# A change to a kernel

A Trainium2 kernel in raw Bass. Each change is traced through the code before it is run; then its result is given, and at the end why.

## The inputs

From the reference program:

~~~python
D_MODEL = 1024
BATCH = 1
SEQ = 1024
DEPTH = 2
DEC_BATCH = 8
DEC_SEQ = 1
PAST_LEN = 1024
PAGE_SIZE = 128
N_EVEN = (DEPTH + 1) // 2
N_ODD = DEPTH // 2
DH_A = 64
H_A = (D_MODEL // 2) // DH_A
H_IDX = 8
D_IDX = 64
TOPK_MAX = 256
QBLK = 128
NUM_BUCKETS = 32
MAX_DISTANCE = 128
H_R = 4
DV_R = (D_MODEL // 2) // H_R
DK_R = DV_R // 2
RET_CHUNK = 128
ROPE_BASE = 10000.0
D_INNER = 2 * D_MODEL
P_SSM = 64
NH_SSM = D_INNER // P_SSM
G_SSM = 8
HPG = NH_SSM // G_SSM
N_STATE = 128
CONV_W = 4
CONV_DIM = D_INNER + 2 * G_SSM * N_STATE
SSD_CHUNK = 128
D_FF = 4 * D_MODEL
EPS = 1e-6
EVEN_SIZES = (H_A * DH_A, H_A * DH_A, H_A * DH_A, H_IDX * D_IDX, D_IDX, H_IDX,
              H_R * DK_R, H_R * DK_R, H_R * DV_R, H_R * DV_R)
EVEN_IN = sum(EVEN_SIZES)
EVEN_OUT = H_A * DH_A + H_R * DV_R
ODD_SIZES = (D_INNER, CONV_DIM, NH_SSM)
ODD_IN = sum(ODD_SIZES)
kernel_name = 'dsa_retention_ssd_hybrid_step'
~~~

The reference program's inputs, by name, type and shape:

~~~text
x_prompt: float32 [1, 1024, 1024]
x_sample: float32 [8, 1, 1024]
cache_k: float32 [1, 80, 128, 8, 64]
cache_v: float32 [1, 80, 128, 8, 64]
cache_idx_k: float32 [1, 80, 128, 64]
state_ret: float32 [1, 8, 4, 64, 128]
state_conv: float32 [1, 8, 3, 4096]
state_ssm: float32 [1, 8, 32, 64, 128]
page_table: int32 [8, 8]
rel_bias: float32 [32, 8]
norm_mix: float32 [2, 1024]
norm_mlp: float32 [2, 1024]
norm_final: float32 [1024]
w_in_even: float32 [1, 1024, 3656]
w_out_even: float32 [1, 1024, 1024]
w_in_odd: float32 [1, 1024, 6176]
conv_w: float32 [1, 4, 4096]
conv_b: float32 [1, 4096]
dt_bias: float32 [1, 32]
a_log: float32 [1, 32]
d_skip: float32 [1, 32]
ssm_norm: float32 [1, 2048]
w_out_odd: float32 [1, 2048, 1024]
w_up: float32 [2, 1024, 4096]
w_down: float32 [2, 4096, 1024]
~~~

## The kernel

This version passes the check below. Parts that the changes do not touch are left out, as marked.

~~~python
from contextlib import ExitStack, contextmanager
import numpy as np
import concourse.bass as bass
from concourse import mybir
F32 = mybir.dt.float32
F32R = mybir.dt.float32r
I32 = mybir.dt.int32
BF16 = mybir.dt.bfloat16
U8 = mybir.dt.uint8
ALU = mybir.AluOpType
ACT = mybir.ActivationFunctionType
AX_X = mybir.AxisListType.X
P = 128
D_MODEL = 1024
KT = D_MODEL // P
SEQ = 1024
NBLK = SEQ // P
NS = 8
TOK = SEQ + NS
# ... lines 20 to 23 left out
DH = 64
# ... lines 25 to 29 left out
DKR = 64
DVR = 128
D_INNER = 2048
PS = 64
NH = 32
G = 8
HPG = NH // G
NST = 128
CW = 4
# ... lines 39 to 45 left out
    def __init__(self, sem, count=0):
        self.sem, self.count, self.reg = sem, count, None
    def value(self):
        return self.count if self.reg is None else self.reg + self.count
    def up(self, ins, by=1):
# ... lines 51 to 117 left out
        self.psum = ctx.enter_context(nc.psum_tensor("psum", [P, 8, 512], F32))
        self.ident = self.take("ident_sb", [P, P])
        self.upto = self.take("upto_sb", [P, P])
        self.ones = self.take("ones_sb", [P, P])
        self.gains = self.take("gains_sb", [P, 5, KT])
        self.eps = self.take("eps_sb", [P, 1])
# ... lines 124 to 142 left out
    def sem(self, name):
        self.names += 1
        sem = self.nc.alloc_semaphore(name=f"{name}_{self.names}")
        self.stage_sems.append(sem)
        return sem
# ... lines 148 to 151 left out
    def hold(self, eng):
        eng.sem_inc(self.s_held[eng.engine], 1)
    def tally(self, name):
        return Tally(self.sem(name))
    def take(self, name, shape, dt=F32):
        n = 2 if dt == BF16 else 4
        for s in shape[1:]:
            n *= s
        self.names += 1
        t = self.nc.alloc_sbuf_tensor_at(f"{name}_{self.names}", shape, dt, offset=self.top)
        self.top += (n + 31) // 32 * 32
        assert self.top <= self.end, (name, self.top, self.end)
        return t
    def bank(self, n, rows=P, cols=512):
        return self.psum[0:rows, n, 0:cols]
    def load_weights(self, sp, u, par, src, width=P, held=False):
# ... lines 168 to 211 left out
    def tile(self, par, t, rows=P):
# ... lines 213 to 228 left out
    B.x_base = B.top
    B.x = B.take("x_sb", [P, KT, TOK])
# ... lines 231 to 320 left out
    B.top = x_end
# ... lines 322 to 324 left out
    def __init__(self, B, gain, width=P, keep=None):
        self.B, self.gain, self.width, self.keep = B, gain, width, keep
# ... lines 327 to 329 left out
        self.rstd = B.take("rstd_sb", [P, TOK])
        B.top = mark
        self.s_rstd, self.s_tmp, self.s_high, self.s_low = (B.sem(n) for n in ("rstd", "normed", "normed_high", "normed_low"))
# ... lines 333 to 344 left out
        B, nc = self.B, self.B.nc
# ... lines 346 to 357 left out
        B, nc = self.B, self.B.nc
# ... lines 359 to 372 left out
        B, nc = self.B, self.B.nc
# ... lines 374 to 388 left out
        B, nc = self.B, self.B.nc
# ... lines 390 to 392 left out
        self.B, self.gain = B, gain
        self.high, self.low = pair if pair else (None, None)
        mark = B.top
        B.top = B.fold_base
        self.sq = B.take("square_sb", [P, TOK])
        self.acc = B.take("square_total_sb", [P, TOK])
        self.rstd = B.take("rstd_sb", [P, TOK])
        B.top = mark
# ... lines 401 to 404 left out
        B, nc = self.B, self.B.nc
# ... lines 406 to 419 left out
        B = self.B
        dve.wait_ge(self.s_high, k + 1)
        B.nc.vector.scalar_tensor_tensor(out=self.low[:, k, :], in0=B.x[:, k, :], scalar=B.gains[:, self.gain, k:k + 1],
                                         in1=self.high[:, k, :].bitcast(F32), op0=ALU.mult,
                                         op1=ALU.subtract).then_inc(self.s_low, 1)
    def first_unit(self, pe, u, width=P):
        B, nc = self.B, self.B.nc
# ... lines 427 to 443 left out
        B, nc = self.B, self.B.nc
# ... lines 445 to 452 left out
        B, nc = self.B, self.B.nc
# ... lines 454 to 463 left out
    def __init__(self, B, layer, norm, pair, U0, after=None):
        self.B, self.norm, self.U0, self.after = B, norm, U0, after
# ... lines 466 to 477 left out
        B = self.B
# ... lines 479 to 489 left out
        B, last = self.B, self.GROUPS - 1
# ... lines 491 to 499 left out
        B, norm, last = self.B, self.norm, self.GROUPS - 1
# ... lines 501 to 535 left out
        B, nc, last = self.B, self.B.nc, self.GROUPS - 1
# ... lines 537 to 583 left out
        B, nc, last = self.B, self.B.nc, self.GROUPS - 1
# ... lines 585 to 619 left out
        self.B, self.fold = B, fold
        mark = B.top
        B.top = B.act_base
        self.rows = B.take("y_rows_sb", [P, NBLK + 1, D_MODEL])
        self.gain = B.take("final_gain_rows_sb", [P, D_MODEL])
        self.rstd = B.take("row_rstd_sb", [P, NBLK + 1])
        B.top = mark
# ... lines 627 to 629 left out
        B, nc = self.B, self.B.nc
# ... lines 631 to 639 left out
    def finish(self, pe):
        B, nc, fold = self.B, self.B.nc, self.fold
        pe.wait_ge(fold.s_sq, KT)
        pe.wait_ge(fold.s_acc, KT - 2)
        for blk in range(NBLK + 1):
            rows = P if blk < NBLK else NS
            c = slice(blk * P, blk * P + rows)
            nc.tensor.matmul(B.psum[0:rows, 2, blk:blk + 1], fold.acc[:, c], B.ones[:, 0:1], start=True, stop=False)
            ins = nc.tensor.matmul(B.psum[0:rows, 2, blk:blk + 1], fold.sq[:, c], B.ones[:, 0:1], start=False, stop=True)
        ins.then_inc(self.s_sum, 1)
        for k in range(KT):
            ins = nc.tensor.transpose(B.psum[0:NS, k // 4, (k % 4) * P:(k % 4 + 1) * P], B.x[:, k, SEQ:TOK], B.ident[:])
        ins.then_inc(self.s_turned, 1)
# ... lines 653 to 658 left out
        B, nc = self.B, self.B.nc
        act.wait_ge(self.s_sum, 1)
        for rows, c in ((P, slice(0, NBLK)), (NS, slice(NBLK, NBLK + 1))):
# ... lines 662 to 664 left out
        for rows, c in ((P, slice(0, NBLK)), (NS, slice(NBLK, NBLK + 1))):
# ... lines 666 to 681 left out
        B = self.B
# ... lines 683 to 695 left out
KEYS_S = PAGES * P + 1
TWO = 32 + HIDX
# ... lines 698 to 710 left out
        self.B = B
# ... lines 712 to 715 left out
        B.bias_rows = B.nc.dram_tensor("bias_rows_scratch", (P, HA, 384), F32, kind="Internal").ap()
# ... lines 717 to 722 left out
        B, nc = self.B, self.B.nc
# ... lines 724 to 729 left out
        B, nc = self.B, self.B.nc
# ... lines 731 to 740 left out
        act.dma_start(self.B.bias_rows, bass.AP(tensor=self.scratch.tensor, offset=0,
                                                ap=[[0, P], [384, HA], [1, 384]])).then_inc(self.s_line, 16)
# ... lines 743 to 746 left out
    B.retention_base = B.top
    B.scores_s = B.take("sample_scores_sb", [NS, KEYS_S + 7])
    B.pages = B.take("page_table_sb", [1, NS * PAGES], I32)
    B.flags = B.nc.alloc_sbuf_tensor_at("flags_sb", [P, 3 * 512 * 4], U8, offset=B.top)
    B.qkv_s = B.take("sample_qkv_rows_sb", [NS, 3, 512])
    B.bias_s = B.take("sample_bias_sb", [P, 2, HA])
    B.even_top = B.top
    B.future = B.take("future_sb", [P, P])
    B.scores = B.take("scores_sb", [P, SCORE_COLS])
# ... lines 756 to 767 left out
    rs = B.take("sample_relu_sb", [TWO, 2, KEYS_S + 7])
# ... lines 769 to 777 left out
    s_small = B.tally("sample_index_ready")
# ... lines 779 to 992 left out
    B.top = mark
class Threshold:
    BITS = 31
    def __init__(self, B, chains, place):
        self.B, self.chains = B, chains
# ... lines 998 to 1005 left out
        for S in chains:
# ... lines 1007 to 1018 left out
    def counts(self, dve, compare):
        for c, S in enumerate(self.chains):
            self.s.up(dve.tensor_scalar(self.flag[c], S, self.at(c), 0.0, compare, ALU.add,
                                        accum_out=self.count[0:S.shape[0], c:c + 1]))
# ... lines 1023 to 1037 left out
        S = self.chains[c]
        rows, n = S.shape
# ... lines 1040 to 1049 left out
class Samples:
# ... lines 1051 to 1060 left out
        self.B = B
# ... lines 1062 to 1075 left out
        B.top = (B.end - 6400) // 64 * 64
        self.bias = B.take("sample_mask_bias_sb", [P, NS, PAGES, HA])
# ... lines 1078 to 1089 left out
        B.top = mark
    def take_ring(self):
        B = self.B
# ... lines 1093 to 1146 left out
        B, nc = self.B, self.B.nc
# ... lines 1148 to 1170 left out
    def probs_dve(self, dve, n):
        B, nc = self.B, self.B.nc
        def step(ins):
            done(dve, ins, self.s_step)
# ... lines 1175 to 1247 left out
        B, nc = self.B, self.B.nc
# ... lines 1249 to 1262 left out
        B, nc = self.B, self.B.nc
# ... lines 1264 to 1269 left out
        B, nc = self.B, self.B.nc
# ... lines 1271 to 1299 left out
    B.qkv = B.take("qkv_sb", [P, 12, TOK])
# ... lines 1301 to 1306 left out
    B.r_scratch = nc.dram_tensor("retention_scratch", (12, P, TOK), F32, kind="Internal").ap()
# ... lines 1308 to 1310 left out
    B.s_spill = s_spill = [B.sem("unit_spilled_even"), B.sem("unit_spilled_odd")]
# ... lines 1312 to 1369 left out
    B.top = mark
def keys_and_values(B, smp):
    nc = B.nc
    B.vn = B.take("v_rows_sb", [P, NBLK, 512])
    B.bias = B.take("bias_sb", [P, HA, 2 * P])
# ... lines 1375 to 1378 left out
    B.s_k, B.s_v = B.sem("k_stored"), B.sem("v_stored")
    steps = [(part, NBLK) for part in range(3)] + [(part, b) for part in (1, 2) for b in range(NBLK)]
# ... lines 1381 to 1444 left out
    B.top = mark
class Rotary:
    FROM = 5 * HA // 2
    def __init__(self, B):
        self.B = B
# ... lines 1450 to 1456 left out
        B = self.B
# ... lines 1458 to 1467 left out
    def dve(self, dve, q):
# ... lines 1469 to 1472 left out
        scale = DKR ** -0.5 if a >= 2 else 1.0
# ... lines 1474 to 1484 left out
def attend(B, smp):
    nc = B.nc
    mark = B.top
    B.rotary = rotary = Rotary(B)
# ... lines 1489 to 1499 left out
    spread = B.take("inverse_spread_sb", [P, 512])
# ... lines 1501 to 1506 left out
        B.sem(x) for x in ("mask_scaled", "near_mask", "logit_products", "far_logits", "logits", "probs", "probs_turned",
                           "probs_copied", "values_weighted", "sum_inverse", "att", "att_high", "att_low"))
# ... lines 1509 to 1533 left out
    with nc.Block() as block:
# ... lines 1535 to 1638 left out
        def _(dve):
            def logits(n):
# ... lines 1641 to 1650 left out
                if far:
                    nc.vector.tensor_tensor_reduce(out=logit[:, n % 3, 0:far], in0=ps[:, 0:far], in1=mask(i)[:, 0:far],
                                                   scale=-DH ** -0.5, scalar=start, op0=ALU.add, op1=ALU.min,
                                                   accum_out=mx[:, n % 3, 0:1]).then_inc(s_far, 1)
                    dve.wait_ge(s_far, n + 1 - 2 * HA)
                    start = mx[:, n % 3, 0:1]
                nc.vector.tensor_tensor_reduce(out=logit[:, n % 3, far:L], in0=ps[:, far:L], in1=near[:, n % NEAR, 0:w],
                                               scale=-DH ** -0.5, scalar=start, op0=ALU.add, op1=ALU.min,
                                               accum_out=mx[:, n % 3, 1:2]).then_inc(s_log, 1)
# ... lines 1660 to 1685 left out
        def _(act):
            def prob(n):
# ... lines 1688 to 1692 left out
                nc.scalar.activation(logit[:, n % 3, 0:L], logit[:, n % 3, 0:L], ACT.Exp, bias=mx[:, n % 3, 1:2], scale=-1.0,
                                     accum_out=total[:, i % 2, h:h + 1]).then_inc(s_prob, 1)
# ... lines 1695 to 1727 left out
    B.top = mark
def retention(B, w_next):
# ... lines 1730 to 1744 left out
    state = B.take("retention_state_sb", [P, 2, 2, P])
# ... lines 1746 to 1990 left out
    B.top = mark
class ProjectAdd:
    def __init__(self, B, w, U0, after):
        self.B, self.w, self.U0, self.after = B, w, U0, after
# ... lines 1995 to 1997 left out
        B, U0 = self.B, self.U0
# ... lines 1999 to 2002 left out
        B, U0 = self.B, self.U0
# ... lines 2004 to 2008 left out
        B, U0 = self.B, self.U0
# ... lines 2010 to 2014 left out
        B, U0 = self.B, self.U0
# ... lines 2016 to 2073 left out
class Steps:
    POOL_K = (0, 2, 4, 6)
    def __init__(self, B, fold, u):
# ... lines 2077 to 2083 stand in the diff
        (self.s_raw, self.s_bias, self.s_soft, self.s_soft_done, self.s_turned, self.s_rows, self.s_values, self.s_ready,
         self.s_sums, self.s_sumc, self.s_exp, self.s_dend, self.s_h, self.s_hc, self.s_ch, self.s_chc) = (B.sem(x) for x in (
# ... lines 2086 to 2088 left out
        self.s_small, self.s_keep = B.sem("small_loaded"), B.sem("x_kept")
# ... lines 2090 to 2093 left out
        B.acs_scratch = B.nc.dram_tensor("decay_sum_scratch", (NH, SEQ), F32, kind="Internal").ap()
# ... lines 2095 to 2118 left out
    def load_small(self, sp):
        B, nc = self.B, self.B.nc
        with nc.allow_non_contiguous_dma("small per-head and per-channel values, once"):
            for n, name in enumerate(("dt_bias", "a_log", "d_skip")):
                sp.dma_start(self.sm[:, n:n + 1], B.i[name].rearrange("o h -> h o")).then_inc(self.s_small, 16)
            for j in range(CW):
# ... lines 2125 to 2131 stand in the diff
            if k == KT - 2:
                B.load_weights(sp, u, self.par, self.w_in[:, :, COL_DT:COL_DT + NH], NH)
            if k == KT - 1:
# ... lines 2135 to 2141 stand in the diff
        self.B.split_high(act, self.u + 1, 1 - self.par)
    def low_first(self, pool):
        self.B.split_low(pool, self.u, self.par, NH)
# ... lines 2145 to 2151 left out
    def store_sums(self, sp):
        sp.wait_ge(self.s_sumc, 2)
        sp.dma_start(self.B.acs_scratch, self.acst[:]).then_inc(self.s_acst, 16)
    def await_stored(self, sp):
        sp.wait_ge(self.s_acst, 16)
# ... lines 2157 to 2163 stand in the diff
        pool.wait_ge(self.s_high, k + 1)
        B.nc.gpsimd.tensor_tensor(B.hl[:, k, :], B.x[:, k, :], B.hh[:, k, :].bitcast(F32),
# ... lines 2166 to 2212 left out
    def act_softplus(self, act):
# ... lines 2214 to 2220 left out
        nc.scalar.activation(self.dtt[:], self.dtt[:], ACT.Exp, scale=-1.0).then_inc(self.s_soft, 1)
        nc.scalar.activation(sm[:, 3:4], sm[:, 1:2], ACT.Exp).then_inc(self.s_soft, 1)
        act.wait_ge(self.s_soft, 3)
        nc.scalar.activation(self.dtt[:], self.dtt[:], ACT.Ln, bias=B.ones[0:NH, 0:1]).then_inc(self.s_soft_done, 1)
# ... lines 2225 to 2231 stand in the diff
        nc.scalar.activation(B.chs[:, :, NS:2 * NS], B.chs[:, :, NS:2 * NS], ACT.Exp).then_inc(self.s_exp, 1)
    def dve_normed(self, dve):
# ... lines 2234 to 2279 left out
    def dve_sums(self, dve):
# ... lines 2281 to 2284 left out
        nc.vector.tensor_copy(B.acs[:], B.psum[:, 5, 0:HC]).then_inc(self.s_sumc, 1)
        nc.vector.tensor_copy(self.tot[:], B.psum[:, 5, HC:2 * HC]).then_inc(self.s_sumc, 1)
        dve.wait_ge(self.s_sumc, 4)
        nc.vector.tensor_tensor(B.dend[:], self.tot[:], B.acs[:], ALU.subtract).then_inc(self.s_sumc, 1)
        dve.wait_ge(self.s_ch, 1)
# ... lines 2290 to 2296 stand in the diff
def mamba_groups(B, nxt, steps):
    nc = B.nc
    mark = B.top
    PAD = CW - 1
    steps.take_lasting()
    pre = B.take("conv_in_sb", [P, 4, PAD + TOK])
    post = B.take("conv_out_sb", [P, 4, TOK])
    z = B.take("z_sb", [P, 2, TOK])
    steps.hrow_base = B.top
    bc = B.take("decay_sum_spread_sb", [P, HPG, SEQ])
    acc = B.take("conv_sum_sb", [P, 2, TOK])
# ... lines 2308 to 2310 left out
    xdt = B.take("x_dt_sb", [P, 2, 256])
    xdec = B.take("x_decayed_sb", [P, 2, 256])
# ... lines 2313 to 2319 stand in the diff
    B.hist = B.take("conv_history_sb", [P, 32, NS * (CW - 1)])
# ... lines 2321 to 2327 stand in the diff
    B.top = steps.hrow_base
    steps.hrow = B.take("history_rows_sb", [NS * (CW - 1), CONV_DIM])
    B.top = B.fold_base
# ... lines 2331 to 2338 stand in the diff
    par = lambda e: (U0 + e) % 2
    w_in = B.i["w_in_odd"][0].rearrange("(k p) n -> p k n", p=P)
    w_pair = lambda c0: w_in[:, :, c0:c0 + G * 256].rearrange("p k (g e m) -> e g p k m", e=2, m=P)
    w_one = lambda c0: w_in[:, :, c0:c0 + G * P].rearrange("p k (g m) -> g p k m", m=P)
# ... lines 2343 to 2353 stand in the diff
    SLOT = {0: [0], 1: [1], 2: [2], 3: [3], 4: [4], 5: [5], 7: [6], 8: [7], 9: [8]}
    def unit(g, e):
# ... lines 2356 to 2361 stand in the diff
        opening()
        if tallies:
            with counted(eng, G - 1, *tallies) as g:
# ... lines 2365 to 2377 left out
    with nc.Block() as block:
        @block.sync
        def _(sp):
# ... lines 2381 to 2391 left out
            def part(g, nx, more):
                if g is not None:
                    sp.wait_ge(S["chunk_y"], g * NBLK)
# ... lines 2395 to 2400 stand in the diff
                    for b in range(NS):
                        sp.dma_start(st[:, b], B.i["state_ssm"][0, b].rearrange("(g c two) q n -> g (two q) c n", g=G, two=2)
                                     [bass.ds(g, 1)].rearrange("o p c n -> p (o c) n")).then_inc(s_st, 16)
# ... lines 2404 to 2408 left out
                if nx is None:
# ... lines 2410 to 2412 left out
                    sp.wait_ge(S["conv_sum"], G * 4)
                    sp.wait_ge(S["conv_rows_turned"], G)
                    nxt.load_x(sp, 0)
                    for e in range(2, 6):
                        nxt.load_unit(sp, e)
# ... lines 2418 to 2423 stand in the diff
            def ahead(sp):
                for e in range(AHEAD):
                    nxt.load_unit(sp, e)
            rounds_ahead(sp, opening, part, ahead)
        @block.gpsimd
        def _(pool):
# ... lines 2430 to 2440 left out
            def store_conv_rows(g):
                pool.wait_ge(S["conv_rows_kept"], g + 1)
                B.hold(pool)
                for j0, n, c0, w in ((0, 2, g * 256, 256), (2, 1, g * P + D_INNER, P), (3, 1, g * P + (D_INNER + G * NST), P)):
                    src = cst[:, j0:j0 + n, :].rearrange("p j c -> p (j c)")
                    pool.dma_start(B.o["conv_prompt"][0, 0][:, bass.ds(c0, w)], src[0:PAD]).then_inc(s_cout, 16)
                    pool.dma_start(B.o["conv_sample"][0, :, CW - 2, :][:, bass.ds(c0, w)], src[PAD:PAD + NS]).then_inc(s_cout, 16)
            def finish(g):
                pool.wait_ge(S["state_rows"], g + 1)
# ... lines 2450 to 2457 stand in the diff
            def opening():
# ... lines 2459 to 2462 left out
                for e in range(2, 6):
# ... lines 2464 to 2470 stand in the diff
                    pool.wait_ge(S["conv_out"], g * 4 + 4)
                    pool.wait_ge(S["sample_gated"], g)
                    diagonals(2)
                for k in range(9):
# ... lines 2475 to 2481 left out
                    if k < NBLK:
                        n = k
                        await_group(pool, S["rows_copied"], g, NBLK, n + 1)
                        B.hold(pool)
                        nc.gpsimd.tensor_tensor(xdec[:, n % 2, :].rearrange("p (h q) -> p h q", h=HPG),
# ... lines 2487 to 2499 stand in the diff
                            B.hold(pool)
                            nc.gpsimd.tensor_tensor(ste[:].rearrange("p (h q) -> p h q", h=HPG),
                                                    state[:, (n - 1) % 2, :].rearrange("p (h q) -> p h q", h=HPG),
# ... lines 2503 to 2541 left out
        def _(pe):
# ... lines 2543 to 2554 left out
                ins.then_inc(B.s_tile, 1)
# ... lines 2556 to 2562 stand in the diff
                for j in range(3):
                    nc.tensor.transpose(B.psum[:, 3, j * P:(j + 1) * P], post[:, j, c], B.ident[:])
                nc.tensor.matmul(B.psum[:, 3, 384:512], post[:, 2, c], post[:, 3, c], start=True, stop=True).then_inc(S["chunk_turned"], 1)
            def scan(g, n):
                if n == 0:
                    pe.wait_ge(B.s_tile_free, unit(g, 5) * 3 + 9)
                    pe.wait_ge(S["conv_rows_kept"], g + 1)
                await_group(pe, S["scores"], g, NBLK, n + 1)
# ... lines 2571 to 2583 stand in the diff
                                 stop=True).then_inc(S["chunk_state_sum"], 1)
            def spread(g, m):
# ... lines 2586 to 2592 stand in the diff
                ins.then_inc(S["spread"], 1)
            def slot(g, k):
# ... lines 2595 to 2600 left out
                if k == 5:
                    spread(g, 1)
                if k == NBLK:
                    sample_sum(g)
# ... lines 2605 to 2617 stand in the diff
                    ins = nc.tensor.transpose(B.psum[0:PAD + NS, 5, j * P:(j + 1) * P], pre[:, j, SEQ:SEQ + PAD + NS], B.ident[:])
# ... lines 2619 to 2640 left out
            def closing(g):
# ... lines 2642 to 2647 left out
                nxt.tile(pe, 1, 0)
                nxt.tile(pe, 1, 1)
                slot(g, 4)
                nxt.tile(pe, 1, 2)
                nxt.tile(pe, 2, 0)
                slot(g, 5)
                nxt.tile(pe, 2, 1)
                nxt.tile(pe, 2, 2)
                slot(g, 6)
                nxt.tile(pe, 3, 0)
                slot(g, 7)
                nxt.tile(pe, 3, 1)
                slot(g, 8)
                nxt.tile(pe, 3, 2)
# ... lines 2662 to 2669 stand in the diff
                    closing(g)
# ... lines 2671 to 2678 left out
                for i in range(5):
                    if nx is not None:
# ... lines 2681 to 2689 stand in the diff
                    pe.wait_ge(S["state"], g * 8 + 8)
# ... lines 2691 to 2693 left out
        def _(act):
# ... lines 2695 to 2712 left out
            def slot(g, k):
                if k == 0:
                    decays(g, 0)
                if k < NBLK:
                    n = k
                    await_group(act, S["chunk_turned"], g, NBLK, n + 1)
                    await_group(act, S["cb_masked"], g, NBLK, n + 1)
                    if n >= 2:
                        await_group(act, S["chunk_state_sum"], g, NBLK, n - 1)
                        await_group(act, S["x_dt"], g, NBLK, n - 1)
                        await_group(act, S["x_d"], g, NBLK, n - 1)
# ... lines 2724 to 2741 stand in the diff
            def opening():
# ... lines 2743 to 2760 left out
            def part(g, nx, more):
# ... lines 2762 to 2765 left out
                for i in range(12):
# ... lines 2767 to 2770 left out
                    if g is not None:
                        for k in SLOT.get(i, []):
                            slot(g, k)
                            if nx is None:
                                for j in {0: (0, 1, 2, 3), 1: (4, 5, 6, 7)}.get(k, ()):
                                    nxt.make_high(act, j)
                                if k in (3, 5, 6):
# ... lines 2778 to 2797 stand in the diff
                        act.wait_ge(S["chunk_turned"], g * 8 + 8)
                        act.wait_ge(S["sample_gated"], g + 1)
                    silu(nx, 0)
                for i in range(6):
                    if nx is not None:
                        if i == 0:
# ... lines 2804 to 2813 stand in the diff
                        silu(nx, {1: 1, 3: 2, 5: 3}[i])
# ... lines 2815 to 2819 left out
        def _(dve):
            def step(ins):
                done(dve, ins, s_dv)
            def scores(g, n):
# ... lines 2824 to 2829 left out
                await_group(dve, S["exps"], g, NBLK, n + 1)
                await_group(dve, S["cb_masked"], g, NBLK, n + 1)
                e = bc[:, :, n * P:(n + 1) * P]
                await_group(dve, S["x_dt"], g, NBLK, n + 1)
                nc.vector.tensor_tensor(e, e, cbm[:, n % 2, :].unsqueeze(1).to_broadcast([P, HPG, P]), ALU.mult).then_inc(S["scores"], 1)
# ... lines 2835 to 2864 stand in the diff
                ins.then_inc(S["outer"], 1)
            def sample_y(g):
                await_group(dve, S["spread"], g, 2, 2)
                dve.wait_ge(S["sample_state"], g + 1)
                for c in range(2):
                    step(nc.vector.tensor_tensor(tmp[:, c], B.psum[:, 6:8, :].rearrange("p a (b n) -> p (a b) n", b=4),
                                                 st[:, :, c, :], ALU.mult))
# ... lines 2872 to 2889 stand in the diff
            def channel(nx, j):
# ... lines 2891 to 2907 left out
            def opening():
# ... lines 2909 to 2923 left out
                convolve(0, 3)
# ... lines 2925 to 2930 stand in the diff
                if g is not None:
                    for k in range(9):
                        if k < NBLK:
                            scores(g, k)
                        if nx is None:
                            for e, t in {3: ((0, 0), (0, 1), (0, 2)), 4: ((1, 0), (1, 1)), 5: ((1, 2), (2, 0)),
                                         6: ((2, 1), (2, 2))}.get(k, ()):
                                nxt.add(dve, e, t, t)
                        if k >= 1:
                            gate(g, k - 1)
# ... lines 2941 to 2969 stand in the diff
            part(G - 1, None)
    B.unit += 6 * G
    B.top = mark
class ProjectOdd:
# ... lines 2974 to 2997 left out
    def high_weights(self, act, n):
        self.B.split_high(act, self.U0 + n, self.par(n))
# ... lines 3000 to 3203 left out
~~~

## The check

Each version is built for the chip and then run in the instruction-level simulator with its race detector on. The run must end, and the outputs must be finite and agree with the reference within bounds. A version can fail by a data race, a semaphore race, a deadlock, NaN or inf, wrong values, a read of memory that it has not written, or a refusal by the build. The simulator fills memory that was never written with NaN and refuses most reads of bytes that still belong to an earlier tile. The race detector takes semaphore waits and drains, with what follows from them, as order. Queue order serves between TensorE's matmuls and transposes, except in the row-tile case below; on another engine it does not order a compute instruction's write after an earlier compute instruction's read, whatever the distance. It also counts as data races, when nothing orders them, two engines on one PSUM bank and 32-partition quadrant, reads included; two matmuls from different row tiles of one tiling mode into one bank and quadrant; and two Pool instructions in which different Q7 cores both read or both write the same 16 partitions, the cores being counted from each operand's start partition. A wait on an engine's compute instruction covers its earlier compute instructions. Most reads of SBUF or PSUM bytes last written under another tensor's name are refused, padding included.

## Change 1, to the kernel above

~~~diff
--- before.py
+++ after.py
@@ -2077,7 +2077,6 @@
         self.B, self.fold, self.u, self.par = B, fold, u, u % 2
         B.cw = B.take("conv_weights_sb", [P, 32, CW + 1])
         B.nw = B.take("ssm_norm_sb", [P, 16])
-        B.dskip = B.take("d_skip_sb", [P, NH])
         self.sm = B.take("head_values_sb", [NH, 4])
         self.small_top = B.top
         self.w_in = B.i["w_in_odd"][0].rearrange("(k p) n -> p k n", p=P)
@@ -2125,7 +2124,6 @@
                 sp.dma_start(B.cw[:, :, j], B.i["conv_w"][0, j].rearrange("(c p) -> p c", p=P)).then_inc(self.s_small, 16)
             sp.dma_start(B.cw[:, :, CW], B.i["conv_b"][0].rearrange("(c p) -> p c", p=P)).then_inc(self.s_small, 16)
             sp.dma_start(B.nw[:], B.i["ssm_norm"][0].rearrange("(c p) -> p c", p=P)).then_inc(self.s_small, 16)
-            sp.dma_start(B.dskip[:], B.i["d_skip"].to_broadcast([P, NH])).then_inc(self.s_small, 16)
     def keep_x(self, sp):
         B, u = self.B, self.u
         for k in range(KT):
@@ -2135,7 +2133,7 @@
                 B.load_weights(sp, u + 1, 1 - self.par, self.w_in[:, :, COL_X:COL_X + P])
             sp.wait_ge(B.s_tile_free, (u - KT + k) * 3 + 9)
             sp.dma_start(B.x_scratch[:, k, :], B.x[:, k, :]).then_inc(self.s_keep, 16)
-        sp.wait_ge(self.s_small, 16 * 10)
+        sp.wait_ge(self.s_small, 16 * 9)
     def high_first(self, act):
         self.B.split_high(act, self.u, self.par, NH)
     def high_second(self, act):
@@ -2157,7 +2155,7 @@
         sp.wait_ge(self.s_shift, 16)
         sp.wait_ge(self.s_hc, 2)
         sp.wait_ge(self.s_chc, 2)
-        sp.wait_ge(self.s_exp, 4)
+        sp.wait_ge(self.s_exp, 3)
         sp.wait_ge(self.s_dend, 1)
     def pool_low(self, pool, k):
         B = self.B
@@ -2225,7 +2223,6 @@
     def act_decays(self, act):
         B, nc = self.B, self.B.nc
         act.wait_ge(self.s_sumc, 5)
-        nc.scalar.activation(B.eacs[:], B.acs[:], ACT.Exp).then_inc(self.s_exp, 1)
         nc.scalar.activation(B.etot[:], self.tot[:], ACT.Exp).then_inc(self.s_exp, 1)
         nc.scalar.activation(B.dend[:], B.dend[:], ACT.Exp).then_inc(self.s_exp, 1)
         act.wait_ge(self.s_chc, 2)
@@ -2290,7 +2287,7 @@
         nc.vector.tensor_copy(B.chs[:].rearrange("p c n -> p (c n)"), B.psum[:, 3, 0:16 * 17]).then_inc(self.s_chc, 2)
     def dve_decay(self, dve):
         B, nc = self.B, self.B.nc
-        dve.wait_ge(self.s_exp, 4)
+        dve.wait_ge(self.s_exp, 3)
         nc.vector.tensor_tensor(B.dend[:], B.dend[:], B.dt[:], ALU.mult).then_inc(self.s_dend, 1)
         dve.wait_ge(self.s_dend, 1)
         dve.wait_ge(self.s_acst, 16)
@@ -2313,7 +2310,8 @@
     xd = B.take("x_d_sb", [P, 2, 256])
     cbm = B.take("cb_masked_sb", [P, 2, P])
     yb = B.take("y_sb", [P, 256])
-    gz = B.take("gated_rows_sb", [P, NBLK, 256])
+    es = B.take("row_decay_spread_sb", [P, 2, SEQ])
+    rs = es[:].rearrange("p j c -> p (j c)")[:, 0:TOK]
     st = B.take("sample_ssm_state_sb", [P, NS, 2, P])
     assert B.top <= steps.small_top, (B.top, steps.small_top)
     B.top = steps.small_top
@@ -2321,7 +2319,6 @@
     early = B.top
     dg = B.take("diagonals_sb", [P, NS, P])
     sml = B.take("sample_small_sb", [P, 8, 16])
-    ss = B.take("square_sums_sb", [P, NBLK + NS])
     assert B.top <= B.fold_base, (B.top, B.fold_base)
     B.top = early
     steps.raw = B.take("dt_raw_sb", [NH, TOK])
@@ -2331,8 +2328,7 @@
     gst = B.take("gated_sb", [P, 2, TOK])
     state = B.take("scan_state_sb", [P, 2, 256])
     ste = B.take("scan_state_decayed_sb", [P, 256])
-    B.eacs = B.take("decay_rows_sb", [P, NBLK * NH])
-    cst = gz[0:PAD + NS, 0:2, :].rearrange("p n (j c) -> p (n j) c", j=2)
+    cst = acc[0:PAD + NS, 0, 0:512].rearrange("p (j c) -> p j c", j=4)
     sst = xd[:, 0, :].rearrange("p (c n) -> p c n", c=2)
     B.g_scratch = nc.dram_tensor("gated_scratch", (16, P, TOK), F32, kind="Internal").ap()
     U0 = B.unit
@@ -2343,11 +2339,13 @@
     w_of = [w_pair(COL_X)[0], w_pair(COL_X)[1], w_one(COL_B), w_one(COL_C), w_pair(COL_Z)[0], w_pair(COL_Z)[1]]
     names = ("conv_sum", "conv_out", "chunk_turned", "chunk_y", "chunk_state_sum", "rows_copied", "differences",
              "exps", "cb_masked", "scores", "x_dt", "x_decayed", "x_d", "state_decayed", "state", "gated",
-             "square_sums", "rstd", "gated_scaled", "gated_turned", "gated_stored_col", "diagonal", "spread", "outer",
+             "squares", "squares_added", "square_sums", "square_sums_log", "rstd", "gated_scaled", "row_decay",
+             "diagonal", "spread", "outer",
              "sample_state", "sample_gated", "sample_sum", "conv_rows_turned", "conv_rows_kept", "state_turned",
-             "state_rows", "pad_set", "sample_scaled", "sample_decayed", "sample_mean", "column_half")
+             "state_rows", "pad_set", "sample_decayed", "sample_mean")
     S = {n: B.sem(n) for n in names}
     s_bc, s_st, s_sto = B.sem("spread_loaded"), B.sem("sample_ssm_loaded"), B.sem("sample_ssm_stored")
+    s_es = B.sem("row_decay_loaded")
     s_gout, s_cout, s_sout = B.sem("gated_stored"), B.sem("conv_rows_stored"), B.sem("state_stored")
     nxt.s_gated_stored, nxt.s_state_stored = s_gout, s_sout
     s_dv = B.tally("vector_step")
@@ -2356,6 +2354,8 @@
         return g * 6 + (U0 + e)
     def await_group(eng, sem, g, per, n):
         eng.wait_ge(sem, g * per + n)
+    def tiles(a):
+        return a.rearrange("p (j c) -> p j c", j=2)
     def head_cols(a, g, n):
         return a[:, bass.ds(g * HPG + n * NH, HPG)]
     def rounds(eng, opening, part, *tallies):
@@ -2395,6 +2395,11 @@
                     B.hold(sp)
                     sp.dma_start(bc[:], bass.AP(tensor=B.acs_scratch.tensor, offset=g * (HPG * SEQ),
                                                 ap=[[0, P], [SEQ, HPG], [1, SEQ]])).then_inc(s_bc, 16)
+                    sp.wait_ge(S["conv_rows_kept"], g + 1)
+                    B.hold(sp)
+                    for two in range(2):
+                        sp.dma_start(es[64 * two:64 * two + 64], bass.AP(tensor=B.acs_scratch.tensor, offset=g * (HPG * SEQ) + two * SEQ,
+                                                                         ap=[[0, 64], [2 * SEQ, 2], [1, SEQ]])).then_inc(s_es, 16)
                     sp.wait_ge(s_sto, g * (16 * NS))
                     sp.wait_ge(S["sample_gated"], g)
                     B.hold(sp)
@@ -2418,6 +2423,7 @@
                     sp.wait_ge(S["chunk_turned"], G * 8)
                     sp.wait_ge(S["sample_gated"], G)
                     sp.wait_ge(S["diagonal"], G * 2)
+                    sp.wait_ge(S["x_d"], G * NBLK)
                     nxt.load_x(sp, 1)
                     nxt.load_x(sp, 2)
                     nxt.load_unit(sp, 6)
@@ -2450,8 +2456,7 @@
                 B.hold(pool)
                 pool.dma_start(B.o["ssm_prompt"][0, 0].rearrange("(g c two) q n -> g (two q) c n", g=G, two=2)
                                [bass.ds(g, 1)].rearrange("o p c n -> p (o c) n"), sst).then_inc(s_sout, 16)
-                pool.wait_ge(S["gated_stored_col"], g * 8 + 8)
-                pool.wait_ge(S["sample_scaled"], g + 1)
+                pool.wait_ge(S["gated_scaled"], g * 2 + 2)
                 B.hold(pool)
                 pool.dma_start(B.g_scratch.rearrange("(g e) p c -> g p e c", e=2)[bass.ds(g, 1)].rearrange("o p e c -> p (o e) c"),
                                gst[:]).then_inc(s_gout, 16)
@@ -2464,7 +2469,7 @@
                     B.split_low(pool, unit(0, e), par(e), pieces=2)
                 B.split_low(pool, unit(1, 0), par(0), pieces=2)
                 pool.wait_ge(steps.s_dend, 1)
-                pool.wait_ge(steps.s_exp, 4)
+                pool.wait_ge(steps.s_exp, 3)
             def part(g, nx, more):
                 splits = [] if nx is None else [1, 2, 3]
                 if g is not None:
@@ -2487,13 +2492,12 @@
                                                 rows[:, n % 2, 0:256].rearrange("p (h q) -> p h q", h=HPG),
                                                 head_cols(B.dend, g, n).unsqueeze(2).to_broadcast([P, HPG, PS]),
                                                 ALU.mult).then_inc(S["x_decayed"], 1)
-                        await_group(pool, S["square_sums"], g, NBLK, max(n - 1, 0))
+                        await_group(pool, S["gated"], g, NBLK, max(n - 1, 0))
                         if n == 0:
                             pool.wait_ge(s_sout, g * 16)
                         B.hold(pool)
-                        nc.gpsimd.tensor_tensor(xd[:, n % 2, :].rearrange("p (h q) -> p h q", h=HPG),
-                                                rows[:, n % 2, 0:256].rearrange("p (h q) -> p h q", h=HPG),
-                                                B.dskip[:, bass.ds(g * HPG, HPG)].unsqueeze(2).to_broadcast([P, HPG, PS]),
+                        nc.gpsimd.tensor_tensor(tiles(xd[:, n % 2, :]), post[:, 0:2, n * P:(n + 1) * P],
+                                                B.chs[:, bass.ds(g * 2, 2), 2 * NS:2 * NS + 1].to_broadcast([P, 2, P]),
                                                 ALU.mult).then_inc(S["x_d"], 1)
                         if n >= 1:
                             await_group(pool, S["state"], g, NBLK, n)
@@ -2556,7 +2560,7 @@
             def turn(g, n):
                 if n == 0:
                     pe.wait_ge(S["conv_out"], g * 4 + 4)
-                    pe.wait_ge(S["gated_stored_col"], g * 8)
+                    pe.wait_ge(S["square_sums_log"], g * 2)
                 await_group(pe, S["rows_copied"], g, NBLK, n)
                 await_group(pe, S["cb_masked"], g, NBLK, n)
                 c = slice(n * P, (n + 1) * P)
@@ -2571,13 +2575,13 @@
                 await_group(pe, S["gated"], g, NBLK, n)
                 await_group(pe, S["state"], g, NBLK, n)
                 c = slice(n * P, (n + 1) * P)
-                for j in range(2):
-                    nc.tensor.transpose(B.psum[:, 5, 256 + j * P:256 + (j + 1) * P], z[:, j, c], B.ident[:])
                 for h in range(HPG):
-                    ins = nc.tensor.matmul(B.psum[:, 4, h * PS:(h + 1) * PS], bc[:, h, c], xdt[:, n % 2, h * PS:(h + 1) * PS],
+                    e, j = 64 * (h % 2), h // 2
+                    ins = nc.tensor.matmul(B.psum[e:e + 64, 4, j * P:(j + 1) * P], xdt[:, n % 2, h * PS:(h + 1) * PS], bc[:, h, c],
                                            start=True, stop=True)
-                if n >= 1:
-                    ins = nc.tensor.matmul(B.psum[:, 4, 256:512], post[:, 3, c], state[:, (n - 1) % 2, :], start=True, stop=True)
+                for j in range(2) if n >= 1 else ():
+                    ins = nc.tensor.matmul(B.psum[:, 4, 256 + j * P:256 + (j + 1) * P], state[:, (n - 1) % 2, j * P:(j + 1) * P],
+                                           post[:, 3, c], start=True, stop=True)
                 ins.then_inc(S["chunk_y"], 1)
                 await_group(pe, S["x_decayed"], g, NBLK, n + 1)
                 nc.tensor.matmul(B.psum[:, 5, 0:256], rows[:, n % 2, 256:384], xdec[:, n % 2, :], start=True,
@@ -2586,7 +2590,7 @@
                 await_group(pe, S["diagonal"], g, 2, m + 1)
                 if m == 0:
                     pe.wait_ge(S["state_rows"], g)
-                    pe.wait_ge(S["sample_scaled"], g)
+                    pe.wait_ge(S["sample_mean"], g)
                 for a in range(2):
                     ins = nc.tensor.matmul(B.psum[:, 6 + a, :], B.ones[:],
                                            dg[:, 4 * a:4 * a + 4, :].rearrange("p b n -> p (b n)"), start=True, stop=True)
@@ -2605,13 +2609,12 @@
             def sample_sum(g):
                 pe.wait_ge(S["sample_gated"], g + 1)
                 nc.tensor.matmul(B.psum[:, 6, 0:16], B.ones[:], sml[:, 3, :], start=True, stop=True).then_inc(S["sample_sum"], 1)
-            def finish(g, n):
-                pe.wait_ge(S["gated_scaled"], g * 8 + n + 1)
-                if n >= 2:
-                    pe.wait_ge(S["gated_stored_col"], g * 8 + n - 1)
-                for j in range(2):
-                    ins = nc.tensor.transpose(B.psum[:, 3 + n % 2, j * P:(j + 1) * P], gz[:, n, j * P:(j + 1) * P], B.ident[:])
-                ins.then_inc(S["gated_turned"], 1)
+            def sum_squares(g):
+                pe.wait_ge(S["squares_added"], g * 8 + 8)
+                pe.wait_ge(S["gated"], g * 8 + 8)
+                for a in range(2):
+                    ins = nc.tensor.matmul(B.psum[:, 3 + a, :], B.ones[:], z[:, 0, a * 512:(a + 1) * 512], start=True, stop=True)
+                ins.then_inc(S["square_sums"], 1)
             def turn_conv_rows(nx):
                 pe.wait_ge(B.s_tile_free, unit(nx, 3) * 3 + 9)
                 for j in range(4):
@@ -2662,8 +2665,7 @@
                 nxt.tile(pe, 4, 0)
                 turn_state(g)
                 nxt.tile(pe, 4, 1)
-                for n in range(NBLK):
-                    finish(g, n)
+                sum_squares(g)
                 nxt.tile(pe, 4, 2)
             def part(g, nx):
                 if nx is None:
@@ -2681,9 +2683,7 @@
                         tile(nx, 4 + (i + 1) // 3, (i + 1) % 3)
                     if g is not None and i == 0:
                         turn_state(g)
-                    if g is not None:
-                        for n in ((0, 1), (2, 3), (4, 5), (6, 7), ())[i]:
-                            finish(g, n)
+                        sum_squares(g)
                 if nx is not None:
                     pe.wait_ge(S["chunk_state_sum"], g * 8 + 8)
                     pe.wait_ge(S["gated"], g * 8 + 8)
@@ -2724,18 +2724,27 @@
                     nc.scalar.copy(rows[:, n % 2, :], B.psum[:, 3, 0:384]).then_inc(S["rows_copied"], 1)
                     if n + 1 < NBLK:
                         decays(g, n + 1)
+                    if n >= 1:
+                        row_decay(g, n)
                 if k >= 2:
                     square(g, k - 2)
+            def row_decay(g, n):
+                if n == 1:
+                    act.wait_ge(s_es, g * 32 + 32)
+                e = es[:, :, n * P:(n + 1) * P]
+                nc.scalar.activation(e, e, ACT.Exp).then_inc(S["row_decay"], 1)
             def square(g, n):
                 await_group(act, S["gated"], g, NBLK, n + 1)
-                nc.scalar.activation(xd[:, n % 2, :], gz[:, n, :], ACT.Square, accum_out=ss[:, n:n + 1]).then_inc(S["square_sums"], 1)
-            def finish(g, n):
-                act.wait_ge(S["gated_turned"], g * 8 + n + 1)
-                B.hold(act)
-                for e in range(2):
-                    nc.scalar.activation(gst[:, e, n * P:(n + 1) * P], B.psum[:, 3 + n % 2, e * P:(e + 1) * P], ACT.Copy,
-                                         scale=B.nw[:, bass.ds(g * 2 + e, 1)]).then_inc(
-                        S["gated_stored_col"] if e == 1 else S["column_half"], 1)
+                c = slice(n * P, (n + 1) * P)
+                nc.scalar.activation(z[:, :, c], gst[:, :, c], ACT.Square).then_inc(S["squares"], 1)
+            def normalize(g):
+                act.wait_ge(S["square_sums"], g + 1)
+                act.wait_ge(S["sample_mean"], g + 1)
+                nc.scalar.activation(rs[:, SEQ:TOK], rs[:, SEQ:TOK], ACT.Ln, bias=B.eps[:, 0:1], scale=1.0 / 256).then_inc(S["square_sums_log"], 1)
+                nc.scalar.activation(rs[:, 0:SEQ].rearrange("p (a c) -> p a c", a=2), B.psum[:, 3:5, :], ACT.Ln, bias=B.eps[:, 0:1],
+                                     scale=1.0 / 256).then_inc(S["square_sums_log"], 1)
+                act.wait_ge(S["square_sums_log"], g * 2 + 2)
+                nc.scalar.activation(rs, rs, ACT.Exp, scale=-0.5).then_inc(S["rstd"], 1)
             def silu(nx, j):
                 act.wait_ge(S["conv_sum"], nx * 4 + j + 1)
                 nc.scalar.activation(post[:, j, :], acc[:, j % 2, :], ACT.Silu).then_inc(S["conv_out"], 1)
@@ -2778,20 +2787,9 @@
                                     nxt.high_weights(act, {3: 2, 5: 3, 6: 4}[k])
                 if g is not None:
                     square(g, NBLK - 1)
-                    act.wait_ge(S["square_sums"], g * 8 + 8)
-                    act.wait_ge(S["sample_mean"], g + 1)
-                    nc.scalar.activation(ss[:], ss[:], ACT.Ln, bias=B.eps[:, 0:1], scale=1.0 / 256).then_inc(S["rstd"], 1)
-                    act.wait_ge(S["rstd"], g * 2 + 1)
-                    nc.scalar.activation(ss[:], ss[:], ACT.Exp, scale=-0.5).then_inc(S["rstd"], 1)
-                    act.wait_ge(S["rstd"], g * 2 + 2)
-                    act.wait_ge(s_gout, g * 16)
-                    for n in range(NBLK):
-                        nc.scalar.activation(gz[:, n, :], gz[:, n, :], ACT.Copy, scale=ss[:, n:n + 1]).then_inc(S["gated_scaled"], 1)
                 if nx is None:
-                    for n in range(NBLK):
-                        finish(g, n)
-                        if n == 3:
-                            nxt.high_weights(act, 5)
+                    normalize(g)
+                    nxt.high_weights(act, 5)
                     return
                 if nx is not None:
                     if g is not None:
@@ -2804,10 +2802,11 @@
                             B.split_high(act, unit(nx, 5), par(5))
                         if i == 3 and more:
                             B.split_high(act, unit(nx + 1, 0), par(0))
+                        if i == 0 and g is not None:
+                            act.wait_ge(S["square_sums"], g + 1)
                         evacuate(nx, 4 + i // 3, i % 3)
-                    if g is not None and 1 <= i <= 4:
-                        finish(g, 2 * i - 2)
-                        finish(g, 2 * i - 1)
+                    if g is not None and i == 0:
+                        normalize(g)
                     if nx is not None and i in (1, 3, 5):
                         if i == 3 and g is not None:
                             act.wait_ge(S["chunk_state_sum"], g * 8 + 8)
@@ -2835,30 +2834,33 @@
             def gate(g, n):
                 await_group(dve, S["chunk_state_sum"], g, NBLK, n + 1)
                 if n == 0:
-                    dve.wait_ge(S["gated_turned"], g * 8)
-                    dve.wait_ge(s_cout, g * 96 + 96)
+                    dve.wait_ge(s_gout, g * 16)
                     nc.vector.tensor_copy(state[:, 0, :], B.psum[:, 5, 0:256]).then_inc(S["state"], 1)
                 else:
                     await_group(dve, S["state_decayed"], g, NBLK - 1, n)
                     nc.vector.tensor_tensor(state[:, n % 2, :], ste[:], B.psum[:, 5, 0:256], ALU.add).then_inc(S["state"], 1)
                 await_group(dve, S["x_d"], g, NBLK, n + 1)
-                y = yb[:]
-                x_d = xd[:, n % 2, :]
-                step(nc.vector.tensor_tensor(x_d, x_d, B.psum[:, 4, 0:256], ALU.add))
+                c = slice(n * P, (n + 1) * P)
+                y, x_d = tiles(yb[:]), tiles(xd[:, n % 2, :])
+                step(nc.vector.tensor_tensor(x_d, x_d, tiles(B.psum[:, 4, 0:256]), ALU.add))
                 if n >= 1:
-                    step(nc.vector.tensor_tensor(y.rearrange("p (h q) -> p h q", h=HPG),
-                                                 B.psum[:, 4, 256:512].rearrange("p (h q) -> p h q", h=HPG),
-                                                 head_cols(B.eacs, g, n).unsqueeze(2).to_broadcast([P, HPG, PS]), ALU.mult))
+                    await_group(dve, S["row_decay"], g, NBLK - 1, n)
+                    step(nc.vector.tensor_tensor(y, tiles(B.psum[:, 4, 256:512]), es[:, :, c], ALU.mult))
                     step(nc.vector.tensor_tensor(y, y, x_d, ALU.add))
                     x_d = y
-                nc.vector.tensor_tensor(gz[:, n, :], x_d, B.psum[:, 5, 256:512], ALU.mult).then_inc(S["gated"], 1)
+                nc.vector.tensor_tensor(gst[:, :, c], x_d, z[:, :, c], ALU.mult).then_inc(S["gated"], 1)
                 await_group(dve, S["gated"], g, NBLK, n + 1)
+            def add_squares(g, n):
+                await_group(dve, S["squares"], g, NBLK, n + 1)
+                c = slice(n * P, (n + 1) * P)
+                nc.vector.tensor_tensor(z[:, 0, c], z[:, 0, c], z[:, 1, c], ALU.add).then_inc(S["squares_added"], 1)
             xs = post[:, 0:2, SEQ:TOK]
             small = lambda i: sml[:, i, :].rearrange("p (c b) -> p c b", c=2)
             def outer(g):
                 dve.wait_ge(S["conv_out"], g * 4 + 4)
                 step(nc.vector.tensor_tensor(small(0), xs, B.chs[:, bass.ds(g * 2, 2), 0:NS], ALU.mult))
                 await_group(dve, S["spread"], g, 2, 1)
+                dve.wait_ge(s_cout, g * 96 + 96)
                 for c in range(2):
                     ins = nc.vector.tensor_tensor(tmp[:, c], B.psum[:, 6:8, :].rearrange("p a (b n) -> p (a b) n", b=4),
                                                   small(0)[:, c, :].unsqueeze(2).to_broadcast([P, NS, P]), ALU.mult)
@@ -2872,18 +2874,17 @@
                 step(nc.vector.tensor_reduce(small(1), tmp, AX_X, ALU.add))
                 step(nc.vector.tensor_tensor(small(0), xs, B.chs[:, bass.ds(g * 2, 2), 2 * NS:2 * NS + 1].to_broadcast([P, 2, NS]), ALU.mult))
                 step(nc.vector.tensor_tensor(small(1), small(1), small(0), ALU.add))
-                step(nc.vector.tensor_tensor(small(2), small(1), z[:, :, SEQ:TOK], ALU.mult))
-                nc.vector.tensor_tensor(small(3), small(2), small(2), ALU.mult).then_inc(S["sample_gated"], 1)
+                step(nc.vector.tensor_tensor(gst[:, :, SEQ:TOK], small(1), z[:, :, SEQ:TOK], ALU.mult))
+                nc.vector.tensor_tensor(small(3), gst[:, :, SEQ:TOK], gst[:, :, SEQ:TOK], ALU.mult).then_inc(S["sample_gated"], 1)
             def sample_mean(g):
                 dve.wait_ge(S["sample_sum"], g + 1)
                 step(nc.vector.tensor_copy(sml[:, 5, :], B.psum[:, 6, 0:16]))
-                nc.vector.tensor_tensor(ss[:, NBLK:], sml[:, 5, 0:8], sml[:, 5, 8:16], ALU.add).then_inc(S["sample_mean"], 1)
-            def sample_norm(g):
-                dve.wait_ge(S["rstd"], g * 2 + 2)
-                step(nc.vector.tensor_tensor(small(2), small(2), ss[:, NBLK:].unsqueeze(1).to_broadcast([P, 2, NS]), ALU.mult))
-                dve.wait_ge(s_gout, g * 16)
-                nc.vector.tensor_tensor(gst[:, :, SEQ:TOK], small(2), B.nw[:, bass.ds(g * 2, 2)].unsqueeze(2)
-                                        .to_broadcast([P, 2, NS]), ALU.mult).then_inc(S["sample_scaled"], 1)
+                nc.vector.tensor_tensor(rs[:, SEQ:TOK], sml[:, 5, 0:8], sml[:, 5, 8:16], ALU.add).then_inc(S["sample_mean"], 1)
+            def scale(g):
+                dve.wait_ge(S["rstd"], g + 1)
+                for j in range(2):
+                    nc.vector.scalar_tensor_tensor(out=gst[:, j, :], in0=gst[:, j, :], scalar=B.nw[:, bass.ds(g * 2 + j, 1)], in1=rs,
+                                                   op0=ALU.mult, op1=ALU.mult).then_inc(S["gated_scaled"], 1)
                 dve.wait_ge(S["state_turned"], g + 1)
                 dve.wait_ge(s_sout, g * 16)
                 nc.vector.tensor_copy(sst, B.psum[:, 7, 0:256].rearrange("p (c n) -> p c n", c=2)).then_inc(S["state_rows"], 1)
@@ -2925,6 +2926,7 @@
                 keep_conv_rows(0)
             def keep_conv_rows(nx):
                 dve.wait_ge(S["conv_rows_turned"], nx + 1)
+                dve.wait_ge(S["conv_out"], nx * 4 + 3)
                 nc.vector.tensor_copy(cst, B.psum[0:PAD + NS, 5, :].rearrange("p (j c) -> p j c", j=4)).then_inc(S["conv_rows_kept"], 1)
                 dve.wait_ge(S["conv_rows_kept"], nx + 1)
             def part(g, nx):
@@ -2941,29 +2943,32 @@
                         if nx is None:
                             for i in {0: (0, 1, 2, 3), 1: (4, 5, 6, 7)}.get(k, ()):
                                 nxt.make_low(dve, i)
+                        if k >= 3:
+                            add_squares(g, k - 3)
                         if k == 2:
                             outer(g)
                         if k == 5:
                             sample_y(g)
+                    add_squares(g, NBLK - 2)
+                    add_squares(g, NBLK - 1)
                     sample_mean(g)
                     if nx is None:
                         nxt.add_unit_beside(dve, 3)
                     if nx is not None:
                         for j in range(2):
                             convolve(nx, j)
-                    sample_norm(g)
+                    scale(g)
                     dve.wait_ge(S["sample_gated"], g + 1)
                     dve.wait_ge(S["sample_state"], g + 1)
                 if nx is not None:
                     for j in range(2, 4):
                         convolve(nx, j)
-                    dve.wait_ge(S["gated_turned"], g * 8 + 8)
                     keep_conv_rows(nx)
             first = s_dv.count
             opening()
             n_first = s_dv.count - first
             CONV = 4 * (2 + 3 + 2)
-            SCAN = (NBLK - 1) * 3 + 1 + 1 + 6 + 2
+            SCAN = (NBLK - 1) * 3 + 1 + 1 + 6 + 1
             assert n_first == CONV, (n_first, CONV)
             with counted(dve, G - 1, (s_dv, CONV + SCAN)) as g:
                 part(g, g + 1)
~~~

### Trace

1. Hunks in order.
- `B.dskip`, its load and `B.eacs` with its exp go; waits become `16 * 9` and `s_exp` 3.
- `gz` becomes `es` [P,2,SEQ], with `rs` as the first TOK columns of its flat row; `ss` goes; `cst` moves into `acc[:, 0]`.
- New semaphores: `squares`, `squares_added`, `square_sums_log`, `row_decay`, `s_es`.
- SP loads `es`, and waits `x_d` before `load_x(1)`.
- Pool's g-store waits `gated_scaled`; `x_d` comes from `post` and `B.chs`.
- PE: `scan` swaps its operands (bank 4), the z transposes go, and `sum_squares` uses banks 3 and 4.
- ACT: `row_decay`, `square` into `z`, `normalize`.
- DVE: `gate` writes `gst`; `add_squares` and `scale` are added; the `s_cout` wait moves to `outer`; `keep_conv_rows` waits `conv_out`.

2. Counts. `load_small` issues 3 + 4 + 1 + 1 = 9 DMAs, so 144 is reachable. `act_decays` leaves `etot`, `dend` and `chs`, three increments, matching each printed wait. DVE steps per group are 1 for gate 0, 3 × 7 for the others, 1 in `outer`, 6 in `sample_y` and 1 in `sample_mean`: 30. `(NBLK - 1) * 3 + 1 + 1 + 6 + 1` is 30.

3. Space. `gz` was 8·256·4 = 8192 bytes and `es` is 2·1024·4 = 8192. `small_top` falls by 128 bytes while the lower total stays. Could the lower assert fail? Its full sum is unavailable, but the bound lies after `cw` (640 bytes), `nw` (64) and `sm` (32 padded). An allocation reaching that last 128-byte strip would already have covered live `cw`. The upper regions only shrink.

4. Operands of `scan`. `xdt` [128 tokens, 64] is now stationary and `bc[:, h, c]` [128, 128] moving, giving [64 channels, 128 tokens]. For h = 0..3 the outputs start at partitions 0, 64, 0, 64 and columns 0, 0, 128, 128. The second product uses state [state dim, 128 channels] and `post[:, 3, c]`, landing at columns 256 and 384. Each is a complete single matmul, so a cleared bit loses no partial sum. K is 128 throughout, so no two row tiles meet.

5. Does `es` match those channels? Partition half `two`, column block j, reads head 4g + two + 2j: offset `g * (HPG * SEQ) + two * SEQ`, stride `2 * SEQ`. Channel tile j holds heads 2j and 2j+1. The largest offset is 28672 + 1024 + 2048 + 1023 = 32767, inside 32·1024. The two DMAs write all 128 partitions; `g * 32 + 32` is their full count.

6. Lifetime of `es`. For g = 0, SP waits `conv_rows_kept` 1. ACT exponentiates chunks 1..7 and DVE waits `row_decay` g·7 + n. Chunk 0 never needs the factor. `sample_mean` writes `rs[:, SEQ:TOK]`, that is `es[:, 1, 0:8]`, inside unused chunk 0 and after the load, since `gate` waited on `row_decay`. `normalize` writes `es[:, 0, :]` after `square_sums`, whose matmul waited `gated` g·8 + 8, so every gate read is done. Reload for g+1 waits `conv_rows_kept` g+2, a DVE instruction behind `scale(g)`, and covers its reads.

7. Can that SP wait cycle? `conv_rows_kept` for group g comes at the end of DVE part g−1, and needs ACT's `silu(g, 2)`, behind a split of unit (g+1, 0). The opening already splits unit (1, 0) on Pool, so it is loaded there; each part advances six units. The exact SP load lines are left out. Nothing printed places a required load after the new wait.

8. `z`. DVE gate reads z; ACT squares chunk n of `gst` into z after `gated` n+1; DVE adds halves after `squares` n+1. At k = 3 DVE needs `squares` 1, produced in ACT slot 2; that slot's earlier demands were met for `scores(g, 3)`, which needed `exps` 4 from its `decays(g, 3)`. At the end, chunks 6 and 7 follow gate 7. `evacuate(nx, 4, 0)` waits `square_sums` g+1 before overwriting. PE issues tile (nx, 4, 1) and then `sum_squares`, without needing that evacuation: the previous unit's bank was freed in the first ACT loop. No cycle there.

9. Banks 3 and 4. `squares_added` 8 follows ACT's last rows copy and DVE's reads; `gated` 8 covers bank 4. ACT reads `B.psum[:, 3:5, :]` as [P,2,512] against `rs` 1024 columns. PE's `turn(g+1, 0)` waits `square_sums_log` 2(g+1), two increments per group. Scaling by 1/256 matches 2·128 summed channels. Bank 6's sample sum is read before the next spread through `sample_mean`.

10. `gst`. Gate 0 waits `s_gout` g·16. Would Pool have issued that store? Pool itself waits `s_sout` g·16 before x_d 0, and both stores sit in `finish(g-1)`, so it has. `sample_y` writes the tail, and its square's read is closed by `sample_sum` before `scale`. ACT's square reads precede `rstd`. `scale` multiplies [P,1032] by [P,1032] in place, with starts at partition 0, and Pool waits both increments.

11. `cst` in `acc[:, 0]`. Conv j = 0 and 2 use it; `conv_out` nx·4 + 3 says silu 2 has read it. Store count is 3·2·16 = 96. The next printed candidate writer is `tmp` in `outer`, after `s_cout` g·96 + 96; `convolve(nx, 0)` is later still. Gate 0 lost this wait but writes no `cst` bytes now.

12. `x_d` reads `post[:, 0:2]` on Pool. `rows_copied` implies `chunk_turned` and so `conv_out`. Reuse: ACT's silu(nx, 0) follows square 7, which needs `gated` 8 and hence `x_d` 8. xd slot n%2 for n = 7 awaits `gated` 6, gates 0..5, so slot 1's last user is finished. The `chs` column is covered by `s_exp` 3, since its exp waited `s_chc`. `sst` in slot 0 is written after all gates, and x_d 0 waits its store.

13. Last group: SP waits `x_d` 8G before `load_x(1)`. DVE does `nxt.add` of units 1 and 2 at k = 4 to 6, before gate 5, on which x_d 7 depends. Is that a cycle? The earlier wait `sample_gated` G already came only at k = 5 after add (2, 0), so units 1 and 2 (at least its first tile) cannot need `load_x(1)` in the passing version. Its tile map is left out; whole-unit loading closes it. Unit 3 is added after the loop.

14. Closing order: PE reaches `sum_squares` after slot 8 and unit 4's second tile; ACT supplied weights 4 at slot 6. DVE adds unit 3 and then waits `rstd`, which ACT produces before weights 5. This advances.

15. Every traced place closed. The riskiest access is `rs` over `es`: it is closed by `gated` g·8 + 8 before `normalize`, and by `conv_rows_kept` before the reload. The residual risk is the unseen SP load order of steps 7 and 13, which could only produce a deadlock. The forecast is a pass.

Verdict before the run: it passes the check (chance of passing: 77 in 100).

### Result

The version passed the check.

## Why change 1 passed

A near version failed with a data race:

~~~text
RaceCondition: Single-core race (core 0)
WRITE(x_sb_20_59) without proper synchronization with prior op READ(conv_out_sb_312_11132) which is Pool instruction #791, but this WRITE is only synchronized with Pool instructions through #789. The current op is SDMA packets on HWDGE queue of SP (qSPDynamicHW) engines 0,1,2,3,4,5,6,7,8,9,10,11,12,13,14,15 (#502 on engine 0).
Prior Instruction I-12070 :  PL TensorTensor out=[dt.float32@x_d_sb_326_11146_set:[[512, 128], [1, 256]]] in=[dt.float32@conv_out_sb_312_11132_set+768:[[4128, 128], [1032, 2], [1, 128]], dt.float32@sample_channel_values_sb_310_11130_set+254:[[272, 128], [17, 2], [0, 128]]] op=AluOpType.mult  update:S[x_d_351]++1
[cut]
~~~

From that version to this one:

~~~diff
--- before.py
+++ after.py
@@ -2396,5 +2396,4 @@
                     sp.dma_start(bc[:], bass.AP(tensor=B.acs_scratch.tensor, offset=g * (HPG * SEQ),
                                                 ap=[[0, P], [SEQ, HPG], [1, SEQ]])).then_inc(s_bc, 16)
-                    sp.wait_ge(S["gated_scaled"], g * 2)
                     sp.wait_ge(S["conv_rows_kept"], g + 1)
                     B.hold(sp)
@@ -2425,4 +2424,5 @@
                     sp.wait_ge(S["sample_gated"], G)
                     sp.wait_ge(S["diagonal"], G * 2)
+                    sp.wait_ge(S["x_d"], G * NBLK)
                     nxt.load_x(sp, 1)
                     nxt.load_x(sp, 2)
~~~

The weak place is the last group. `x_d` used to read `rows[:, n % 2, 0:256]`; it now reads `post[:, 0:2, n * P:(n + 1) * P]` on Pool, and in the last round SP reloads x over those bytes.

The near version lacked `sp.wait_ge(S["x_d"], G * NBLK)`. Its message pairs an SP DMA write to `x_sb` with Pool #791, a read of `conv_out_sb` at +768. As 768 = 6·128, that is chunk 6. Ordering reached only #789. The load is likely `nxt.load_x(sp, 1)` or `nxt.load_x(sp, 2)`; the message does not say which.

The neighbouring waits stop short. `sample_gated` G comes from `sample_y` at k = 5, after gate 4, which had waited only for that group's first five `x_d` increments. `diagonal` does not cover the later ones here, as the message shows. `x_d` at 8G covers all eight reads.

The near version's other extra wait, on `gated_scaled`, did not prevent the race. The rule, that a DMA write over bytes an engine reads needs a wait or an explicit drain, with what follows from them, reaching that read, comes from the message and the stated check. Pool's eighth `x_d` waits only for gates 0 to 5, and `sample_gated` already came after adds up to (2, 0), so no printed line closes a cycle with the new wait.

On a chip. No chip run of this version is shown, and a pass in the simulator leaves that open.

The trace in hindsight. The forecast was right, but the real risk was met only halfway. Step 12 covered reuse of `post` by the next group, through square 7 and `gated` 8; that ordering is absent for the x reload in the last group. Step 13 quoted the deciding wait, yet tested it only as a possible deadlock and never named the race it prevents. Step 15 then ranked `rs` over `es` as riskiest.

Recounted and confirmed: 9 small loads, 30 steps, offset 32767, 96 for `s_cout`.

Steps 7, 8 and 13 rested on left-out load and tile lines, step 3 on unprinted placement, and step 11 on the unprinted place of `tmp`. The pass settles those doubts for the simulator only.

To carry over. When an operand is moved to another buffer, as `x_d` from `rows` to `post`, find every later DMA that reuses the new buffer's bytes, the last round included, and check that its waits reach the final read.
